# A change to a kernel

A Trainium2 kernel in raw Bass. Each change is traced through the code before it is run; then its result is given, and at the end why.

## The inputs

From the reference program:

~~~python
D_MODEL = 1024
BATCH = 1
SEQ = 1024
DEPTH = 1
DEC_BATCH = 1
DEC_SEQ = 64
PAST_LEN = 2048
CHUNK = 64
MIX_WIDTH = D_MODEL
DN_HEADS = 4
DN_DK = 128
DN_DV = 128
DN_QK = DN_HEADS * DN_DK
DN_WIDTH = DN_HEADS * DN_DV
DN_CONV_CH = 2 * DN_QK + DN_WIDTH
CONV_W = 4
AT_HEADS = 8
AT_DH = 64
AT_WIDTH = AT_HEADS * AT_DH
BAND_CHUNKS = 8
WINDOW = BAND_CHUNKS * CHUNK
BAND = (BAND_CHUNKS + 1) * CHUNK
MAX_REL = 128
N_REL = 2 * MAX_REL + 1
PEER_HEADS = 8
N_KEYS = 128
N_EXPERTS = N_KEYS * N_KEYS
PEER_TOPK = 16
PEER_DKEY = 256
PEER_HALF = PEER_DKEY // 2
PEER_BLOCK = 256
EPS = 1e-6
IN_WIDTH = 3 * AT_WIDTH + DN_CONV_CH + DN_WIDTH + 2 * DN_HEADS
SPLIT_POINTS = [AT_WIDTH, 2 * AT_WIDTH, 3 * AT_WIDTH, 3 * AT_WIDTH + DN_CONV_CH,
                3 * AT_WIDTH + DN_CONV_CH + DN_WIDTH, 3 * AT_WIDTH + DN_CONV_CH + DN_WIDTH + DN_HEADS]
kernel_name = 'hybrid_deltanet_chunkband_peer_step'
_drawn_inputs = setup_inputs
def setup_inputs(seed: int = 0) -> dict:
    key = jax.random.key(seed)
    ks = jax.random.split(key, 24)
    f32 = jnp.float32
    nrm = lambda k, shape, s: jax.random.normal(k, shape, f32) * s
    P = min(WINDOW, PAST_LEN)
    dt = jnp.exp(jax.random.uniform(ks[5], (DEPTH, DN_HEADS), f32, np.log(1e-3), np.log(1e-1)))
    return {
        'x_prompt': nrm(ks[0], (BATCH, SEQ, D_MODEL), 1.0),
        'x_sample': nrm(ks[1], (DEC_BATCH, DEC_SEQ, D_MODEL), 1.0),
        'cache_attn_k': nrm(ks[2], (DEPTH, DEC_BATCH, P, AT_HEADS, AT_DH), 1.0),
        'cache_attn_v': nrm(ks[3], (DEPTH, DEC_BATCH, P, AT_HEADS, AT_DH), 1.0),
        'state_dn_conv': nrm(ks[4], (DEPTH, DEC_BATCH, CONV_W - 1, DN_CONV_CH), 1.0),
        'state_dn': nrm(ks[6], (DEPTH, DEC_BATCH, DN_HEADS, DN_DK, DN_DV), 0.3),
        'ln1': 1.0 + nrm(ks[7], (DEPTH, D_MODEL), 0.02),
        'w_in': nrm(ks[8], (DEPTH, D_MODEL, IN_WIDTH), D_MODEL ** -0.5),
        'conv_w': nrm(ks[9], (DEPTH, CONV_W, DN_CONV_CH), CONV_W ** -0.5),
        'a_log': jnp.log(jax.random.uniform(ks[10], (DEPTH, DN_HEADS), f32, 1.0, 16.0)),
        'dt_bias': dt + jnp.log(-jnp.expm1(-dt)),
        'dn_norm': 1.0 + nrm(ks[11], (DEPTH, DN_DV), 0.02),
        'q_norm': 1.0 + nrm(ks[12], (DEPTH, AT_DH), 0.02),
        'k_norm': 1.0 + nrm(ks[13], (DEPTH, AT_DH), 0.02),
        'rel_bias': nrm(ks[14], (DEPTH, AT_HEADS, N_REL), 0.1),
        'attn_norm': 1.0 + nrm(ks[15], (DEPTH, AT_WIDTH), 0.02),
        'w_out': nrm(ks[16], (DEPTH, MIX_WIDTH, D_MODEL), MIX_WIDTH ** -0.5),
        'ln2': 1.0 + nrm(ks[17], (DEPTH, D_MODEL), 0.02),
        'peer_wq': nrm(ks[18], (DEPTH, D_MODEL, PEER_HEADS * PEER_DKEY), D_MODEL ** -0.5),
        'peer_keys': nrm(ks[19], (DEPTH, PEER_HEADS, 2, N_KEYS, PEER_HALF), PEER_HALF ** -0.5),
        'peer_u': nrm(ks[20], (DEPTH, N_EXPERTS, D_MODEL), D_MODEL ** -0.5),
        'peer_v': nrm(ks[21], (DEPTH, N_EXPERTS, D_MODEL), 0.5),
    }
def setup_inputs(seed=0):
    import zlib
    import numpy as np
    out = dict(_drawn_inputs(seed))
    spreads = {}
    factors = {}
    for name, (base, spread) in spreads.items():
        noise = np.random.default_rng([zlib.crc32(name.encode()), seed]).standard_normal(out[name].shape)
        drawn = base * np.exp(spread * noise) if base else spread * noise
        out[name] = __import__('jax').numpy.asarray(drawn.astype(out[name].dtype))
    for name, factor in factors.items():
        out[name] = (out[name] * factor).astype(out[name].dtype)
    return out
~~~

## The kernel

This version passes the check below. Parts that the changes do not touch are left out, as marked.

~~~python
from contextlib import ExitStack, contextmanager
import numpy as np
import concourse.bass as bass
from concourse import mybir
F32 = mybir.dt.float32
BF16 = mybir.dt.bfloat16
F32R = mybir.dt.float32r
U32 = mybir.dt.uint32
ALU = mybir.AluOpType
ACT = mybir.ActivationFunctionType
AX = mybir.AxisListType
P = 128
D = 1024
KD = D // P
SEQ = 1024
DEC = 64
TOK = SEQ + DEC
PT = SEQ // P
NT = PT + 1
PADTOK = NT * P
CHUNK = 64
H_AT = 8
DH = 64
H_DN = 4
DK = 128
AT_W = H_AT * DH
DN_W = H_DN * DK
CONV_W = 4
HALO = CONV_W - 1
# ... lines 30 to 38 stand in the diff
BAND = BAND_TILES * P
MAX_REL = 128
N_REL = 2 * MAX_REL + 1
PH = 8
NK = 128
# ... lines 44 to 52 stand in the diff
DBASE = GT * P
DTOK = SEQ - DBASE
GTOK = TOK - DTOK
def rows_of(t):
    return P if t < PT else DEC
class Steps:
    def __init__(self, sem, names):
        self.sem, self.names, self.emitted = sem, list(names), 0
    def at(self, t, name):
        return t * len(self.names) + self.names.index(name) + 1
    def one(self, name):
        assert self.names[self.emitted % len(self.names)] == name, name
        self.emitted += 1
        return 1
def reach(eng, sem, value):
    if not (isinstance(value, int) and value <= 0):
        eng.wait_ge(sem, value)
def normed_transposed(nc, tag, source, gain, hi, lo, ident_d, eps_d, beside=None, pads=(), keep=None, beside_pe=None):
# ... lines 71 to 75 left out
    with ExitStack() as ctx:
        def sb(name, shape, dt=F32):
            return ctx.enter_context(nc.sbuf_tensor(f"{tag}_{name}", shape, dt))
        def sem(name):
            return ctx.enter_context(nc.semaphore(f"{tag}_{name}"))
# ... lines 81 to 83 left out
        stat = sb("stat", [P, 3, NT])
        ident = sb("ident", [P, P])
        gain_sb = sb("gain", [P, D])
        eps = sb("eps", [P, 1])
        psum = ctx.enter_context(nc.psum_tensor(f"{tag}_turned", [P, 2, KD, P], F32))
# ... lines 89 to 93 left out
        kept = [sem("kept0"), sem("kept1")]
# ... lines 95 to 97 left out
        block = ctx.enter_context(nc.Block())
        @block.sync
        def _(sp):
# ... lines 101 to 114 left out
        def _(act):
            nc.scalar.preload_act_table_set("natural_log_exp_and_others")
            act.wait_ge(consts, 48)
            def step(name, *args, **kw):
                nc.scalar.activation(*args, **kw).then_inc(act_done.sem, act_done.one(name))
# ... lines 120 to 144 left out
        def _(pe):
# ... lines 146 to 158 left out
        def _(dve):
# ... lines 160 to 162 left out
            def step(name, ins):
                ins.then_inc(dve_done.sem, dve_done.one(name))
            def scaled(t):
                n = rows_of(t)
                dve.wait_ge(act_done.sem, act_done.at(0, f"rstd{t}"))
                if t >= 2:
                    dve.wait_ge(turned, t - 1)
                    if t - 2 in keep:
                        dve.wait_ge(kept[t % 2], kept_by(t - 2, t % 2))
# ... lines 172 to 175 left out
            for t in range(NT):
                n = rows_of(t)
                if t + 1 < NT:
                    scaled(t + 1)
# ... lines 180 to 186 stand in the diff
        h_hi = ctx.enter_context(nc.sbuf_tensor("h_hi", [P, KD, PADTOK], F32R))
        h_lo = ctx.enter_context(nc.sbuf_tensor("h_lo", [P, KD, PADTOK], F32R))
        w_raw = ctx.enter_context(nc.sbuf_tensor("pj_w_raw", [P, KD, COLS], F32))
        w_first = ctx.enter_context(nc.semaphore("pj_w_first"))
        w_view = w_in.rearrange("(k p) n -> p k n", p=P)
        def sb(name, shape, dt=F32):
            return ctx.enter_context(nc.sbuf_tensor(f"pj_{name}", shape, dt))
        def sem(name):
            return ctx.enter_context(nc.semaphore(f"pj_{name}"))
        w_loaded, w_high, w_low = sem("w_loaded"), sem("w_high"), sem("w_low")
        loads, finish = ctx.enter_context(relative_bias_loads(nc, I, toeplitz))
        def beside(pool):
            loads(pool)
            pool.dma_start(w_raw[:, :, :], w_view[:, :, 0:COLS]).then_inc(w_first, 16)
# ... lines 201 to 204 left out
        w_hi = sb("w_hi", [P, 2, KD, COLS], F32R)
        w_lo = sb("w_lo", [P, 2, KD, COLS], F32R)
        def first_high(act):
            nc.scalar.activation(w_hi[:, 0, :, :], w_raw[:, :, :], ACT.Copy).then_inc(w_high, 1)
        def first_low(dve):
            dve.wait_ge(w_high, 1)
            nc.vector.tensor_tensor(w_lo[:, 0, :, :], w_raw[:, :, :], w_hi[:, 0, :, :].bitcast(F32),
                                    ALU.subtract).then_inc(w_low, 1)
        finish(bias, first_high, first_low)
        out = sb("out", [P, RING, COLS])
# ... lines 215 to 249 stand in the diff
        def _(pool):
# ... lines 251 to 296 stand in the diff
N_CAND = sum(WIDTHS)
ROW_GROUPS = [(a, next((b for b in range(a, TOPK) if WIDTHS[b] != WIDTHS[a]), TOPK)) for a in range(TOPK)
              if a == 0 or WIDTHS[a] != WIDTHS[a - 1]]
class Router:
    def __init__(self, nc, ctx, wq, keys, ident_d, iota_d, starts_d):
        def sb(name, shape, dt=F32):
            return ctx.enter_context(nc.sbuf_tensor(f"rt_{name}", shape, dt))
        def sem(name):
            return ctx.enter_context(nc.semaphore(f"rt_{name}"))
        self.nc, self.wq = nc, wq
        self.w_raw = sb("w_raw", [P, 2, KD, P])
        self.w_hi = sb("w_hi", [P, 2, KD, P], F32R)
        self.w_lo = sb("w_lo", [P, 2, KD, P], F32R)
        self.keys = sb("keys", [P, 2 * PH, NK])
        self.ident = sb("ident", [P, P])
# ... lines 312 to 315 left out
        self.consts, self.w_loaded = sem("consts"), [sem("w_loaded0"), sem("w_loaded1")]
        self.w_first, self.w_high, self.w_low = sem("w_first"), sem("w_high"), sem("w_low")
    def load(self, iota):
# ... lines 319 to 332 left out
        nc, (h_hi, h_lo) = self.nc, hg
# ... lines 334 to 344 left out
def route(nc, hg, hd, router, iota, sel_i, sel_j, sel_g, eid_u, eid_v, gate_n):
    with ExitStack() as ctx:
        def sb(name, shape, dt=F32):
            return ctx.enter_context(nc.sbuf_tensor(f"rt_{name}", shape, dt))
        def sem(name):
            return ctx.enter_context(nc.semaphore(f"rt_{name}"))
        w_raw, w_hi, w_lo, keys_sb, ident = router.w_raw, router.w_hi, router.w_lo, router.keys, router.ident
        query = sb("query", [P, PADTOK])
        score = sb("score", [P, 2, NT, NK])
        rest = sb("rest", [P, NT, NK])
# ... lines 355 to 377 left out
        consts, cleared, w_loaded = router.consts, sem("cleared"), router.w_loaded
        w_high, w_low, queried, query_out = router.w_high, router.w_low, sem("queried"), sem("query_out")
# ... lines 380 to 396 left out
        block = ctx.enter_context(nc.Block())
        @block.sync
        def _(sp):
            with sp.Fori(1, PH) as h:
                for p in range(2):
                    sp.wait_ge(w_high, h * 2 + p - 1)
                    sp.wait_ge(w_low, h * 2 + p - 1)
                    sp.dma_start(w_raw[:, p, :, :], router.wq[h * 2 + p]).then_inc(w_loaded[p], 16)
            sp.wait_ge(named, 2)
            sp.dma_start(eid_u[DEC:P, DBASE:GTOK], eid_s[0:DEC, :]).then_inc(moved, 16)
            sp.dma_start(gate_n[DEC:P, DBASE:GTOK], chosen[0:DEC, 2, PT, DEC:P]).then_inc(moved, 16)
            sp.wait_ge(moved, 32)
        @block.scalar
        def _(act):
# ... lines 411 to 531 left out
                def step(name, ins):
                    ins.then_inc(look.sem, 1)
                    dve.wait_ge(look.sem, look.at(h, name))
# ... lines 535 to 563 left out
                    dve.wait_ge(top.sem, top.at(hp, "rest"))
# ... lines 565 to 572 left out
                def step(name, ins, wait=True):
                    ins.then_inc(pick.sem, 1)
                    if wait:
                        dve.wait_ge(pick.sem, pick.at(h, name))
# ... lines 577 to 658 left out
            def body(h, blocks_left):
                for q, steps in enumerate((pick, look)):
                    look_up(h, q, steps)
                    if blocks_left:
                        low(h * 2 + 4 + q, q)
# ... lines 664 to 685 left out
        self.ident = ctx.enter_context(nc.sbuf_tensor("ex_ident", [P, P], F32))
# ... lines 687 to 694 left out
        def sb(name, shape, dt=F32):
            return ctx.enter_context(nc.sbuf_tensor(f"gt_{name}", shape, dt))
        def sem(name):
            return ctx.enter_context(nc.semaphore(f"gt_{name}"))
# ... lines 699 to 703 left out
        one = sb("one", [P, 1])
        negated, measured, compared_a = sem("negated"), sem("measured"), sem("compared_a")
        out = [sb("out0", [P, NK, GB]), sb("out1", [P, NK, GB])]
        psum = ctx.enter_context(nc.psum_tensor("gt_psum", [P, 4, 4, NK], F32))
# ... lines 708 to 710 left out
        multiplied, copied = sem("multiplied"), sem("copied")
        stored = [sem("stored0"), sem("stored1")]
        Q = GB // 4
        block = ctx.enter_context(nc.Block())
# ... lines 715 to 727 left out
            def body(b, slot, before):
                sp.wait_ge(copied, b * Q + Q)
                sp.dma_start(gates[:, :, bass.ds(b, 1), :].rearrange("g i b x -> i g (b x)"),
                             out[slot][:, :, :].rearrange("p (g j) t -> p g (j t)", j=JG)).then_inc(stored[slot], 16)
# ... lines 732 to 761 left out
            def body(b, first):
                for q in range(Q):
                    s = (4 * q) % OH
                    if not (first and q < OH // 4):
                        pool.wait_ge(multiplied, b * Q + q + 1 - OH // 4)
                    pool.wait_ge(compared_j, b * Q + q + 1)
                    nc.gpsimd.tensor_tensor(gate_j[:, s:s + 4, :], hot_j[:, s:s + 4, :], spread(sel_g, b, q),
                                            ALU.mult).then_inc(gated, 1)
# ... lines 770 to 855 left out
    def put(self, eng, table, time, what, before=False):
# ... lines 857 to 860 left out
def experts(nc, hd, gates, u, v, u_rows, v_rows, x2, h2_tiles, y_rows, ahead, eid_u, eid_v, gate_n):
    h_hi, h_lo = hd
# ... lines 863 to 867 left out
    with ExitStack() as ctx:
        def sb(name, shape, dt=F32):
            return ctx.enter_context(nc.sbuf_tensor(f"ex_{name}", shape, dt))
        def sem(name):
            return ctx.enter_context(nc.semaphore(f"ex_{name}"))
# ... lines 873 to 879 left out
        ident, spike, row_u, h2n = ahead.ident, ahead.spike, ahead.row_u, ahead.h2n
# ... lines 881 to 1138 left out
        with nc.Block() as block:
            turned, done = sem("turned"), sem("done")
            stored, x_loaded = [sem(f"stored{i}") for i in range(XR)], [sem(f"x_loaded{i}") for i in range(XR)]
            @block.sync
            def _(sp):
                for n in range(XR):
                    sp.dma_start(x[:, n, :], x2(GT + n)).then_inc(x_loaded[n], 16)
                for n in range(XR):
                    sp.wait_ge(done, n + 1)
                    sp.dma_start(y_rows(GT + n), x[:, n, :]).then_inc(stored[n], 16)
                for n in range(XR):
                    sp.wait_ge(stored[n], 16)
# ... lines 1151 to 1153 left out
            def _(pe):
                for t in range(PT - GT):
                    if t >= 2:
                        pe.wait_ge(done, t - 1)
                    for d in range(KD):
                        last = nc.tensor.transpose(banks(t)[:, d // 4, (d % 4) * P:(d % 4 + 1) * P],
                                                   y[:, d, t * P:(t + 1) * P], ident[:, :])
                    last.then_inc(turned, 1)
            @block.vector
            def _(dve):
                for t in range(PT - GT):
                    dve.wait_ge(x_loaded[t], 16)
                    dve.wait_ge(turned, t + 1)
                    xt = x[:, t, :].rearrange("p (a b) -> p a b", a=2)
                    nc.vector.tensor_tensor(xt, xt, banks(t)[:, :, :], ALU.add).then_inc(done, 1)
# ... lines 1169 to 1203 left out
def relative_bias_loads(nc, I, toeplitz):
    with ExitStack() as ctx:
        def sem(name):
            return ctx.enter_context(nc.semaphore(f"rb_{name}"))
# ... lines 1208 to 1211 left out
        psum = ctx.enter_context(nc.psum_tensor("rb_psum", [P, 4, 512], F32))
# ... lines 1213 to 1216 left out
        def loads(pool):
# ... lines 1218 to 1225 left out
            src = bass.AP(tensor=toeplitz.tensor, offset=0, ap=[[1, P], [TOE, H_AT], [1, BAND]])
            pool.dma_start(skew[:, :, :], src).then_inc(written, 16)
            pool.wait_ge(written, 32)
        def finish(bias, beside_act, beside_dve):
            with nc.Block() as block:
                block.scalar(beside_act)
                @block.vector
                def _(dve):
                    for n, (h, half) in enumerate(parts):
                        if n == 10:
                            beside_dve(dve)
                        dve.wait_ge(flipped, n + 1)
                        cols = slice(half * BAND // 2, (half + 1) * BAND // 2)
                        nc.vector.tensor_tensor(bias[:, h, cols], psum[:, n % 4, 0:BAND // 2], outside[:, cols],
                                                ALU.add).then_inc(masked, 1)
                @block.tensor
                def _(pe):
                    for n, (h, half) in enumerate(parts):
                        if n >= 4:
                            pe.wait_ge(masked, n - 3)
                        nc.tensor.matmul(psum[:, n % 4, 0:BAND // 2], flip[:, :],
                                         skew[:, h, half * BAND // 2:(half + 1) * BAND // 2], start=True, stop=True)\
                            .then_inc(flipped, 1)
        yield loads, finish
class MixConstants:
    def __init__(self, nc, ctx):
        def sb(name, shape):
            return ctx.enter_context(nc.sbuf_tensor(f"mx_{name}", shape, F32))
        self.nc = nc
        self.cs = sb("consts", [P, C_MIX])
        self.head_gain = sb("head_gain", [P, 2 * AT_W])
        self.conv_w = sb("conv_w", [P, CONV_BLOCKS, CONV_W])
        self.cat_gain = sb("cat_gain", [P, KD])
        self.dn_small = sb("dn_small", [P, 4, H_DN])
        self.loaded = ctx.enter_context(nc.semaphore("mx_loaded"))
    def load(self, pool, I):
        pool.dma_start(self.cs[:, :], I["consts"][:, 0:C_MIX]).then_inc(self.loaded, 16)
        pool.dma_start(self.conv_w[:, :, :], I["conv_w"]).then_inc(self.loaded, 16)
        pool.dma_start(self.cat_gain[:, 0:H_DN], I["attn_norm"]).then_inc(self.loaded, 16)
        for h in range(H_DN):
            with self.nc.allow_non_contiguous_dma("128 numbers, one to a partition"):
                pool.dma_start(self.cat_gain[:, H_DN + h:H_DN + h + 1], I["dn_norm"]).then_inc(self.loaded, 16)
        for half, name in enumerate(("q_norm", "k_norm")):
            pool.dma_start(self.head_gain[:, half * AT_W:(half + 1) * AT_W].rearrange("p (h d) -> p h d", d=DH),
                           I[name].unsqueeze(0).to_broadcast([P, H_AT, DH])).then_inc(self.loaded, 16)
# ... lines 1271 to 1277 stand in the diff
        with nc.Block() as block:
            @block.scalar
            def _(act):
                nc.scalar.activation(dn_small[:, 2, :], dn_small[:, 0, :], ACT.Exp).then_inc(setup, 1)
            @block.vector
            def _(dve):
                nc.vector.tensor_scalar(head_gain[:, 0:AT_W], head_gain[:, 0:AT_W], DH ** -0.5, None,
# ... lines 1285 to 1291 stand in the diff
        head = min(heads, key=lambda h: (h[0], h[1]))
        try:
            head[0] = next(head[2])
        except StopIteration:
            heads.remove(head)
# ... lines 1297 to 1303 stand in the diff
    eps = cs[:, C_EPS:C_EPS + 1]
    lnq = cs[:, C_LNQ:C_LNQ + 1]
    one = cs[:, C_ONE:C_ONE + 1]
    with ExitStack() as ctx:
        def sb(name, shape, dt=F32):
            return ctx.enter_context(nc.sbuf_tensor(f"mx_{name}", shape, dt))
        def sem(name):
# ... lines 1311 to 1318 stand in the diff
        wide = sb("wide", [P, 2 * AT_W])
        ssq, ssl, rsq = sb("ssq", [P, 16]), sb("ssl", [P, 16]), sb("rsq", [P, 16])
        grow, brow, dec = sb("grow", [P, 4, P]), sb("brow", [P, 4, P]), sb("dec", [P, 4, P])
        small = sb("small", [P, 19, H_DN])
        zs, qT = sb("zs", [P, 2, 4, P]), sb("qT", [P, 2, 4, P])
# ... lines 1324 to 1326 left out
        kT = sb("kT", [P, 4, KV_RING, P])
        vh = sb("vh", [P, KV_RING, AT_W])
        T, Z, W = sb("T", [P, 4, P]), sb("Z", [P, 4, P]), sb("W", [P, 4, P])
        wT, vn, S = sb("wT", [P, 4, P]), sb("vn", [P, 4, P]), sb("S", [P, 4, P])
# ... lines 1331 to 1337 left out
        stat = sb("stat", [P, 4])
        cat = sb("cat", [P, D])
        catT = sb("catT", [P, KD, P])
        xt = sb("xt", [P, D])
        SC, PTp, OB, X, Y, Zb = (ctx.enter_context(nc.psum_tensor(f"mx_bank{n}", [P, w * 512], F32))
# ... lines 1343 to 1354 stand in the diff
                      "qg", "kbn", "kd", "vb", "AT", "QK"])
        cp = Steps(sem("core_pe"), ["A"] + [f"{a}{s}" for s in lv for a in ("w", "t", "z")[::1 if s < lv[-1] else 2]] + ["wT", "vn", "o", "ds"])
        ca = Steps(sem("core_act"), ["wT", "vn", "o", "osq", "oln", "ors"])
        cd = Steps(sem("core_dve"), ["T0", "T", "Z0", "Z"] + [f"{a}{s}" for s in lv for a in ("W", "T", "Z")[::1 if s < lv[-1] else 2]]
                   + ["oss", "S", "oz", "cat1"])
        ap_ = Steps(sem("attend_pe"), [x for h in range(H_AT + 2) for x in
                                       ([f"pv{h - 2}"] if h >= 2 else []) + ([f"sc{h}"] if h < H_AT else [])
                                       + ([f"pt{h - 1}"] if 1 <= h <= H_AT else [])])
        aa = Steps(sem("attend_act"), [x for h in range(H_AT + 1) for x in
# ... lines 1364 to 1366 left out
        ad = Steps(sem("attend_dve"), [f"{a}{h}" for h in range(H_AT) for a in ("sm", "nt")]
                   + ["inv", "ao"])
        ad.names.insert(ad.names.index(f"sm{ON_DVE_PTC + 1}"), f"ptc{ON_DVE_PTC}")
        op, od = Steps(sem("out_pe"), ["catT", "out0", "out1"]), Steps(sem("out_dve"), ["catT", "x2a", "x2b"])
# ... lines 1371 to 1377 stand in the diff
            seen = min(t, PAST_TILES) if t < PT else PAST_TILES
            slots = [(t - seen + n) % KV_RING for n in range(seen + 1)]
            return slots, (BAND_TILES - len(slots)) * P
# ... lines 1381 to 1383 left out
        def on(eng, steps, t, name):
            if t >= 0:
                eng.wait_ge(steps.sem, steps.at(t, name))
# ... lines 1387 to 1391 left out
        def nothing(t):
            yield 0
        @block.sync
# ... lines 1395 to 1418 stand in the diff
                    dst = (outs["p_k"][(t - PT + PAST_TILES) * P:(t - PT + PAST_TILES + 1) * P, :] if t < PT
                           else outs["s_k"])
                    sp.dma_start(dst, wide[0:rows_of(t), AT_W:2 * AT_W]).then_inc(k_kept, 16)
            for t in range(NT):
                n = rows_of(t)
                if t == PT:
                    on(sp, ap_, t - 1, f"pv{H_AT - 1}")
                    for m in range(PAST_TILES):
                        slot = (t - PAST_TILES + m) % KV_RING
                        sp.dma_start(vh[:, slot, :], I["cache_v"][m * P:(m + 1) * P, :]).then_inc(pastv_loaded, 16)
# ... lines 1429 to 1434 left out
                if t >= 1:
                    on(sp, od, t - 1, "x2b")
                    sp.dma_start(x2_tile(t - 1), xt[0:rows_of(t - 1), :]).then_inc(x2_stored, 16)
                    sp.wait_ge(x2_stored, 16 * t)
                sp.dma_start(xt[0:n, :], x_tile(t)).then_inc(x_loaded, 16)
                if t + 1 < NT:
                    keep_keys(t + 1)
# ... lines 1442 to 1456 stand in the diff
                nc.scalar.activation(out, in_, func, **kw).then_inc(steps.sem, steps.one(name))
            def front(t):
                par = t % 2
                yield 1.1
                act.wait_ge(pj_loaded, 16 * (t + 1))
                on(act, fd, t - 1, "kscale")
                step(fa, "expb", small[:, EB, :], pj[:, C_B:C_B + H_DN], ACT.Exp, scale=-1.0)
                on(act, fd, t, "aabs")
# ... lines 1465 to 1475 stand in the diff
                yield 13
                on(act, fp, t, "brow")
                step(fa, "brow", brow[:, :, :], Z3, ACT.Copy)
# ... lines 1479 to 1483 left out
                if t > PT - PAST_TILES:
                    act.wait_ge(k_kept, 16 * (t - PT + PAST_TILES))
# ... lines 1486 to 1538 left out
            def attend(t):
                slots, at = band(t)
# ... lines 1541 to 1571 left out
            run_tiles(front, core, attend, nothing)
        @block.vector
# ... lines 1574 to 1580 stand in the diff
                ins.then_inc(steps.sem, steps.one(name))
            def then(steps, t, name, ins):
                step(steps, name, ins)
                on(dve, steps, t, name)
            def level(s):
                return cs[:, C_LEVEL + s * P:C_LEVEL + (s + 1) * P].unsqueeze(1).to_broadcast([P, 4, P])
# ... lines 1587 to 1600 stand in the diff
                on(dve, fp, t - 1, "brow")
                step(fd, "beta", nc.vector.reciprocal(small[:, BETA, :], small[:, EB1, :]))
                then(fd, t, "apre", tt_(small[:, APRE, :], pj[:, C_A:C_A + H_DN], dn_small[:, 1, :], ALU.add))
                step(fd, "aabs", nc.vector.scalar_tensor_tensor(small[:, AABS, :], small[:, APRE, :], -1.0,
                                                                small[:, APRE, :], ALU.mult, ALU.max))
# ... lines 1606 to 1609 left out
                if t == PT:
                    nc.vector.memset(small[DEC:P, BETA, :], 0.0)
                    step(fd, "gz", nc.vector.memset(small[DEC:P, G, :], 0.0))
                else:
# ... lines 1614 to 1625 stand in the diff
                            last = nc.vector.scalar_tensor_tensor(cy[:, c, :], src, w, cy[:, c, :], ALU.mult, ALU.add)
                    step(fd, f"tap{r}{i}", last)
                for n, tick in enumerate((2.5, 3.5, 5.5, 6.5, 7.5, 9.5, 10.5, 11.5, 13.5, 14.5, 15.5, 15.7)):
# ... lines 1629 to 1631 left out
                        step(fd, "gcol", nc.vector.tensor_copy(small[:, GCOL, :], Zb[:, 0:H_DN]))
# ... lines 1633 to 1689 left out
            def core(t):
                par = t % 2
# ... lines 1692 to 1723 left out
            def attend(t):
                slots, at = band(t)
# ... lines 1726 to 1747 left out
            def finish(t):
# ... lines 1749 to 1753 left out
                for half in range(2):
# ... lines 1755 to 1757 left out
                    cols = slice(half * 512, (half + 1) * 512)
# ... lines 1759 to 1761 left out
        def _(pe):
            mm, tr = nc.tensor.matmul, nc.tensor.transpose
            def done(steps, name, ins):
                ins.then_inc(steps.sem, steps.one(name))
            def heads(out, lhs, rhs):
                for h in range(H_DN):
# ... lines 1768 to 1786 stand in the diff
                yield 10
                on(pe, fd, t, "gcol")
                for h in range(H_DN):
# ... lines 1790 to 1829 left out
            def core(t):
                par = t % 2
# ... lines 1832 to 1869 left out
            def attend(t):
                slots, at = band(t)
# ... lines 1872 to 1935 left out
IN_SHAPES = dict(
    x_prompt=(SEQ, D), x_sample=(DEC, D), cache_k=(WINDOW, AT_W), cache_v=(WINDOW, AT_W),
    conv_state=(P, CONV_BLOCKS, HALO), state=(H_DN, DK, DK), ln1=(1, D), w_in=(D, IN_W),
    conv_w=(P, CONV_BLOCKS, CONV_W), a_log=(1, H_DN), dt_bias=(1, H_DN), dn_norm=(DK, 1), q_norm=(1, DH),
    k_norm=(1, DH), rel_bias=(H_AT, N_REL), attn_norm=(P, AT_W // P), w_out=(D, D), ln2=(1, D),
# ... lines 1941 to 1952 stand in the diff
    gates = nc.dram_tensor("gates", [GROUPS, P, NB, JG * GB], F32, kind="Internal").ap()
    x_tile = rows(I["x_prompt"], I["x_sample"])
    x2_tile = rows(x2, x2[SEQ:TOK, :])
    h2_tiles = [h2_rows[t * P:(t + 1) * P, :] for t in range(GT)] + [h2_rows[DBASE:GTOK, :]]
    ident_d, eps_d = I["consts"][:, C_IDENT:C_IDENT + P], I["consts"][:, C_EPS:C_EPS + 1]
# ... lines 1958 to 1965 stand in the diff
        hd = sb("h2d_hi", [P, KD, DTOK], F32R), sb("h2d_lo", [P, KD, DTOK], F32R)
        eid_u, eid_v, gate_n = sb("eid_u", [P, GTOK], U32), sb("eid_v", [P, GTOK], U32), sb("gate_n", [P, GTOK])
        ahead = FirstExperts(nc, ctx)
        with nc.sbuf_tensor("sel_i", [P, PADTOK], F32, side="right") as sel_i, nc.sbuf_tensor("sel_j", [P, PADTOK], F32, side="right") as sel_j, \
                nc.sbuf_tensor("sel_g", [P, PADTOK], F32, side="right") as sel_g, \
                nc.sbuf_tensor("iota", [P, NK], F32, side="right") as iota:
            with nc.sbuf_tensor("h2g_hi", [P, KD, GTOK], F32R) as g_hi, \
                    nc.sbuf_tensor("h2g_lo", [P, KD, GTOK], F32R) as g_lo, ExitStack() as routing:
                def part(g, d):
                    def at(t, n):
# ... lines 1976 to 1989 left out
        experts(nc, hd, gates, I["u"], I["v"], I["u_rows"], I["v_rows"], x2_tile, h2_tiles,
                rows(O["y_prompt"], O["y_sample"]), ahead, eid_u, eid_v, gate_n)
def laid_out(inputs):
# ... lines 1993 to 2003 stand in the diff
        wq=a["peer_wq"].reshape(KD, P, 2 * PH, P).transpose(2, 1, 0, 3),
        keys=a["peer_keys"].reshape(2 * PH, NK, P).transpose(2, 0, 1),
        u=a["peer_u"].reshape(NK, GROUPS, JG, KD, P).transpose(1, 4, 2, 3, 0),
        v=a["peer_v"].reshape(NK, GROUPS, JG, D).transpose(1, 0, 2, 3), u_rows=a["peer_u"], v_rows=a["peer_v"],
        consts=constants())
def kernel(**inputs):
# ... lines 2010 to 2013 left out
    I = {k: nc.dram_tensor(f"in_{k}", shape, F32, kind="ExternalInput").ap() for k, shape in IN_SHAPES.items()}
    O = {k: nc.dram_tensor(f"out_{k}", shape, F32, kind="ExternalOutput").ap() for k, shape in OUT_SHAPES.items()}
# ... lines 2016 to 2021 stand in the diff
            o["s_k"].reshape(1, 1, DEC, H_AT, DH), o["s_v"].reshape(1, 1, DEC, H_AT, DH),
            o["s_conv"][None, None], o["s_state"][None, None])
~~~

## The check

Each version is built for the chip and then run in the instruction-level simulator with its race detector on. The run must end, and the outputs must be finite and agree with the reference within bounds. A version can fail by a data race, a semaphore race, a deadlock, NaN or inf, wrong values, a read of memory that it has not written, or a refusal by the build. The simulator fills memory that was never written with NaN and refuses most reads of bytes that still belong to an earlier tile.

## Change 1, to the kernel above

~~~diff
--- before.py
+++ after.py
@@ -30,9 +30,10 @@
 CONV_CH = 3 * DN_W
 CONV_BLOCKS = CONV_CH // P
 IN_W = 3 * AT_W + CONV_CH + DN_W + 2 * H_DN
-C_AK, C_AV, C_DN, C_Z = AT_W, 2 * AT_W, 3 * AT_W, 3 * AT_W + CONV_CH
+C_AK, C_AV, C_Z = AT_W, 2 * AT_W, 3 * AT_W
 C_B = C_Z + DN_W
 C_A = C_B + H_DN
+TOK_W = C_A + H_DN
 WINDOW = 8 * CHUNK
 PAST_TILES = WINDOW // P
 BAND_TILES = PAST_TILES + 1
@@ -44,9 +45,11 @@
 TOPK = 16
 EPS = 1e-6
 NEG = -1e30
-COLS = 450
-TAIL = IN_W % COLS
-FULL_BLOCKS = IN_W // COLS
+COLS = 412
+CONV_COLS = 3 * P
+TOK_BLOCKS = [(c, min(COLS, TOK_W - c)) for c in range(0, TOK_W, COLS)]
+COL_BLOCKS = TOK_BLOCKS + [(c, CONV_COLS) for c in range(TOK_W, IN_W, CONV_COLS)]
+TCHUNKS = ((0, 364), (364, 362), (726, 362))
 LEVELS = 7
 RING = 3
 GT = 4
@@ -180,7 +183,7 @@
                 dve.wait_ge(act_done.sem, act_done.at(0, f"high{t}"))
                 step(f"low{t}", nc.vector.tensor_tensor(lo(t, n), psum[:, t % 2, :, 0:n], hi(t, n).bitcast(F32),
                                                         ALU.subtract))
-def project(nc, I, x_tile, proj, toeplitz, bias, mc):
+def project(nc, I, x_tile, proj, conv_in, toeplitz, bias, mc):
     w_in = I["w_in"]
     ident_d, eps_d = I["consts"][:, C_IDENT:C_IDENT + P], I["consts"][:, C_EPS:C_EPS + 1]
     with ExitStack() as ctx:
@@ -215,35 +218,25 @@
         psum = ctx.enter_context(nc.psum_tensor("pj_acc", [P, 4, 512], F32))
         products, copied = sem("products"), sem("copied")
         stored = [sem(f"stored{i}") for i in range(RING)]
-        blocks = FULL_BLOCKS + 1
-        def width(cb):
-            return TAIL if isinstance(cb, int) and cb == FULL_BLOCKS else COLS
-        def each_block(eng, body):
-            body(0, 0)
-            body(1, 1)
-            with eng.Fori(1, FULL_BLOCKS // 2) as i:
-                body(i * 2, 0)
-                body(i * 2 + 1, 1)
-            for cb in range(FULL_BLOCKS // 2 * 2, blocks):
-                body(cb, cb % 2)
+        blocks = len(COL_BLOCKS)
+        def units(cb):
+            start, w = COL_BLOCKS[cb]
+            if cb < len(TOK_BLOCKS):
+                return [(w, proj[t * P:(t + 1) * P, start:start + w]) for t in range(NT)]
+            first = (start - TOK_W) // P
+            return [(n, conv_in[:, first + c, at:at + n]) for c in range(CONV_COLS // P) for at, n in TCHUNKS]
         block = ctx.enter_context(nc.Block())
         @block.sync
         def _(sp):
-            def load(cb):
-                w = width(cb)
-                start = cb * COLS
-                sp.dma_start(w_raw[:, :, 0:w], w_view[:, :, bass.ds(start, w)]).then_inc(w_loaded, 16)
-            def body(cb, par):
-                if not (isinstance(cb, int) and cb == blocks - 1):
+            for cb in range(blocks):
+                if cb + 1 < blocks:
+                    start, w = COL_BLOCKS[cb + 1]
                     sp.wait_ge(w_high, cb + 1)
                     sp.wait_ge(w_low, cb + 1)
-                    load(cb + 1)
-                w = width(cb)
-                for t in range(NT):
+                    sp.dma_start(w_raw[:, :, 0:w], w_view[:, :, start:start + w]).then_inc(w_loaded, 16)
+                for t, (n, there) in enumerate(units(cb)):
                     sp.wait_ge(copied, cb * NT + t + 1)
-                    sp.dma_start(proj[t * P:(t + 1) * P, bass.ds(cb * COLS, w)],
-                                 out[:, t % RING, 0:w]).then_inc(stored[t % RING], 16)
-            each_block(sp, body)
+                    sp.dma_start(there, out[:, t % RING, 0:n]).then_inc(stored[t % RING], 16)
             for s in stored:
                 sp.wait_ge(s, 16 * (NT // RING) * blocks)
         @block.gpsimd
@@ -251,46 +244,44 @@
             mc.load(pool, I)
         @block.scalar
         def _(act):
-            def body(cb, par):
-                if not (isinstance(cb, int) and cb == blocks - 1):
-                    reach(act, products, cb * NT)
-                    w = width(cb + 1)
+            for cb in range(blocks):
+                if cb + 1 < blocks:
+                    w = COL_BLOCKS[cb + 1][1]
+                    if cb:
+                        act.wait_ge(products, cb * NT)
                     act.wait_ge(w_loaded, cb * 16 + 16)
-                    nc.scalar.activation(w_hi[:, 1 - par, :, 0:w], w_raw[:, :, 0:w], ACT.Copy).then_inc(w_high, 1)
-                w = width(cb)
-                for t in range(NT):
+                    nc.scalar.activation(w_hi[:, (cb + 1) % 2, :, 0:w], w_raw[:, :, 0:w], ACT.Copy).then_inc(w_high, 1)
+                for t, (n, _) in enumerate(units(cb)):
                     act.wait_ge(products, cb * NT + t + 1)
-                    reach(act, stored[t % RING], (cb * (NT // RING) + t // RING) * 16)
-                    nc.scalar.activation(out[:, t % RING, 0:w], psum[:, t % 4, 0:w], ACT.Copy).then_inc(copied, 1)
-            each_block(act, body)
+                    before = cb * (NT // RING) + t // RING
+                    if before:
+                        act.wait_ge(stored[t % RING], before * 16)
+                    nc.scalar.activation(out[:, t % RING, 0:n], psum[:, t % 4, 0:n], ACT.Copy).then_inc(copied, 1)
         @block.vector
         def _(dve):
-            def body(cb, par):
-                if not (isinstance(cb, int) and cb == blocks - 1):
-                    w = width(cb + 1)
-                    dve.wait_ge(w_high, cb + 2)
-                    nc.vector.tensor_tensor(w_lo[:, 1 - par, :, 0:w], w_raw[:, :, 0:w],
-                                            w_hi[:, 1 - par, :, 0:w].bitcast(F32), ALU.subtract).then_inc(w_low, 1)
-            each_block(dve, body)
+            for cb in range(blocks - 1):
+                w, par = COL_BLOCKS[cb + 1][1], (cb + 1) % 2
+                dve.wait_ge(w_high, cb + 2)
+                nc.vector.tensor_tensor(w_lo[:, par, :, 0:w], w_raw[:, :, 0:w], w_hi[:, par, :, 0:w].bitcast(F32),
+                                        ALU.subtract).then_inc(w_low, 1)
         @block.tensor
         def _(pe):
-            def body(cb, par):
-                w = width(cb)
+            for cb in range(blocks):
                 pe.wait_ge(w_low, cb + 1)
-                for t in range(NT):
-                    if t >= 4:
+                for t, (cols, _) in enumerate(units(cb)):
+                    if cb * NT + t >= 4:
                         pe.wait_ge(copied, cb * NT + t - 3)
-                    else:
-                        reach(pe, copied, cb * NT)
-                    cols = slice(t * P, (t + 1) * P)
                     n = 0
-                    for a, b in ((h_hi, w_hi), (h_lo, w_hi), (h_hi, w_lo)):
+                    for h, w in ((h_hi, w_hi), (h_lo, w_hi), (h_hi, w_lo)):
                         for k in range(KD):
-                            last = nc.tensor.matmul(psum[:, t % 4, 0:w], a[:, k, cols], b[:, par, k, 0:w],
-                                                    start=(n == 0), stop=(n == 3 * KD - 1))
+                            if cb < len(TOK_BLOCKS):
+                                a, b = h[:, k, t * P:(t + 1) * P], w[:, cb % 2, k, 0:cols]
+                            else:
+                                c, at = t // len(TCHUNKS), TCHUNKS[t % len(TCHUNKS)][0]
+                                a, b = w[:, cb % 2, k, c * P:(c + 1) * P], h[:, k, at:at + cols]
+                            last = nc.tensor.matmul(psum[:, t % 4, 0:cols], a, b, start=(n == 0), stop=(n == 3 * KD - 1))
                             n += 1
                     last.then_inc(products, 1)
-            each_block(pe, body)
 RCHUNKS = ((0, DBASE), (DBASE, DTOK), (SEQ, DEC))
 WIDTHS = [TOPK // (a + 1) for a in range(TOPK)]
 STARTS = [sum(WIDTHS[:a]) for a in range(TOPK)]
@@ -1271,7 +1262,7 @@
         pool.dma_start(self.dn_small[:, 0, :], I["a_log"].to_broadcast([P, H_DN])).then_inc(self.loaded, 16)
         pool.dma_start(self.dn_small[:, 1, :], I["dt_bias"].to_broadcast([P, H_DN])).then_inc(self.loaded, 16)
         pool.wait_ge(self.loaded, 16 * (7 + H_DN))
-def mix(nc, I, proj, x_tile, x2_tile, outs, bias, mc):
+def mix(nc, I, proj, conv_in, x_tile, x2_tile, outs, bias, mc):
     with ExitStack() as ctx:
         dn_small, head_gain = mc.dn_small, mc.head_gain
         setup = ctx.enter_context(nc.semaphore("mx_setup"))
@@ -1285,7 +1276,7 @@
                                         ALU.mult).then_inc(setup, 1)
                 dve.wait_ge(setup, 2)
                 nc.vector.tensor_scalar(dn_small[:, 3, :], dn_small[:, 2, :], -1.0, None, ALU.mult).then_inc(setup, 1)
-        mix_tiles(nc, I, proj, x_tile, x2_tile, outs, mc.cs, bias, head_gain, mc.conv_w, mc.cat_gain, dn_small)
+        mix_tiles(nc, I, proj, conv_in, x_tile, x2_tile, outs, mc.cs, bias, head_gain, mc.conv_w, mc.cat_gain, dn_small)
 def interleave(*programs):
     heads = [[next(p), n, p] for n, p in enumerate(programs)]
     while heads:
@@ -1297,7 +1288,7 @@
 KV_RING = BAND_TILES + 1
 ON_DVE_PTC = 3
 (EB, EB1, BETA, APRE, AABS, AMAX, AEXP, ASP, SPL, G, GCOL, GLG, EGC, EKD, BNEG, KSC, OSS, OLN, ORS) = range(19)
-def mix_tiles(nc, I, proj, x_tile, x2_tile, outs, cs, bias, head_gain, conv_w, cat_gain, dn_small):
+def mix_tiles(nc, I, proj, conv_in, x_tile, x2_tile, outs, cs, bias, head_gain, conv_w, cat_gain, dn_small):
     ident = cs[:, C_IDENT:C_IDENT + P]
     ones = cs[:, C_ONES:C_ONES + P]
     tri = cs[:, C_TRI:C_TRI + P]
@@ -1311,8 +1302,8 @@
             return ctx.enter_context(nc.semaphore(f"mx_{name}"))
         w_out = sb("w_out", [P, KD, D])
         w_loaded = sem("w_loaded")
-        pj = sb("pj", [P, IN_W])
-        cbuf = sb("cbuf", [P, CONV_BLOCKS, HALO + P])
+        pj = sb("pj", [P, TOK_W])
+        cbuf = sb("cbuf", [P, 2, CONV_BLOCKS, HALO + P])
         cy = sb("cy", [P, CONV_BLOCKS, P])
         csq = sb("csq", [P, 8, P])
         qkd = sb("qkd", [P, 8, P])
@@ -1343,12 +1334,12 @@
                                  for n, w in enumerate((2, 2, 1, 1, 1, 1)))
         X3, Y3, Z3 = (b.ap().rearrange("p (h n) -> p h n", h=4) for b in (X, Y, Zb))
         lv = list(range(1, LEVELS))
-        fp = Steps(sem("front_pe"), ["conv0", "conv1", "conv2", "gcol", "grow", "brow", "qT", "kT", "normq", "normk",
+        fp = Steps(sem("front_pe"), ["gcol", "grow", "brow", "qT", "kT", "normq", "normk",
                                      "k", "v", "kk", "qk"])
-        fa = Steps(sem("front_act"), ["expb", "absexp", "lnsp", "conv0", "conv1", "conv2", "grow", "brow", "egrow",
+        fa = Steps(sem("front_act"), ["expb", "absexp", "lnsp", "grow", "brow", "egrow",
                                       "sq", "silu", "siluz", "sqln", "rsq", "csq", "qT", "expcol", "dec", "kT",
                                       "lnq", "lnk", "rs"])
-        fd = Steps(sem("front_dve"), ["halo", "eb1", "beta", "apre", "aabs", "amax", "sp", "g", "gz"]
+        fd = Steps(sem("front_dve"), ["eb1", "beta", "apre", "aabs", "amax", "sp", "g", "gz"]
                    + [x for n in range(3 * CONV_W) for x in
                       (["gcol"] if n == 5 else []) + [f"tap{n // CONV_W}{n % CONV_W}"]]
                    + ["ssq", "qkn0", "qkn", "dif", "glg", "egl", "decT", "m1", "bneg", "kscale", "strict", "qkd",
@@ -1371,7 +1362,8 @@
         pj_loaded, vh_loaded = sem("pj_loaded"), sem("vh_loaded")
         x_loaded, x2_stored, kept, k_kept = sem("x_loaded"), sem("x2_stored"), sem("kept"), sem("k_kept")
         pastk_loaded, pastv_loaded = [sem("pastk_loaded0"), sem("pastk_loaded1")], sem("pastv_loaded")
-        halo_loaded, state_loaded = sem("halo_loaded"), sem("state_loaded")
+        conv_loaded, state_loaded = [sem("conv_loaded0"), sem("conv_loaded1")], sem("state_loaded")
+        conv_kept = sem("conv_kept")
         past_turned, past_copied, init = sem("past_turned"), sem("past_copied"), sem("init")
         block = ctx.enter_context(nc.Block())
         def band(t):
@@ -1395,24 +1387,27 @@
         def _(sp):
             def front_loads(t):
                 if t >= 1:
-                    on(sp, fp, t - 1, "conv2")
                     on(sp, fa, t - 1, "siluz")
                     on(sp, fd, t - 1, "qkn0")
                 sp.dma_start(pj[:, :], proj[t * P:(t + 1) * P, :]).then_inc(pj_loaded, 16)
                 on(sp, ap_, t - 2, f"pv{H_AT - 1}")
                 sp.dma_start(vh[:, t % KV_RING, :], proj[t * P:(t + 1) * P, C_AV:C_AV + AT_W]).then_inc(vh_loaded, 16)
+                load_conv(t)
+            def load_conv(t):
+                on(sp, fd, t - 2, "tap23")
+                here = cbuf[:, t % 2, :, :]
+                before = HALO if 0 < t < PT else 0
+                sp.dma_start(here[:, :, HALO - before:HALO + rows_of(t)],
+                             conv_in[:, :, t * P - before:t * P + rows_of(t)]).then_inc(conv_loaded[t % 2], 16)
                 if t == PT:
-                    on(sp, fd, t - 1, "tap23")
                     with nc.allow_non_contiguous_dma("three rows before the sample's"):
-                        sp.dma_start(cbuf[:, :, 0:HALO], I["conv_state"]).then_inc(halo_loaded, 16)
+                        sp.dma_start(here[:, :, 0:HALO], I["conv_state"]).then_inc(conv_loaded[t % 2], 16)
             sp.wait_ge(init, 1)
             front_loads(0)
             sp.dma_start(w_out[:, :, :], I["w_out"].rearrange("(k p) n -> p k n", p=P)).then_inc(w_loaded, 16)
             first = SEQ - WINDOW
             sp.dma_start(outs["p_v"], proj[first:SEQ, C_AV:C_AV + AT_W]).then_inc(kept, 16)
             sp.dma_start(outs["s_v"], proj[SEQ:TOK, C_AV:C_AV + AT_W]).then_inc(kept, 16)
-            sp.dma_start(outs["p_conv"], proj[SEQ - HALO:SEQ, C_DN:C_DN + CONV_CH]).then_inc(kept, 16)
-            sp.dma_start(outs["s_conv"], proj[TOK - HALO:TOK, C_DN:C_DN + CONV_CH]).then_inc(kept, 16)
             def keep_keys(t):
                 if t >= PT - PAST_TILES:
                     on(sp, fd, t, "qkn")
@@ -1442,15 +1437,21 @@
                 if t == PT - 1:
                     on(sp, cd, t, "S")
                     sp.dma_start(outs["p_state"].rearrange("h k v -> k h v"), S[:, :, :]).then_inc(kept, 16)
-                    sp.wait_ge(kept, 16 * 5)
+                    sp.wait_ge(kept, 16 * 3)
                     sp.dma_start(S[:, :, :], I["state"].rearrange("h k v -> k h v")).then_inc(state_loaded, 16)
             on(sp, od, NT - 1, "x2b")
             sp.dma_start(x2_tile(NT - 1), xt[0:DEC, :]).then_inc(x2_stored, 16)
             on(sp, cd, NT - 1, "S")
             sp.dma_start(outs["s_state"].rearrange("h k v -> k h v"), S[:, :, :]).then_inc(kept, 16)
-            sp.wait_ge(kept, 16 * 6)
+            sp.wait_ge(kept, 16 * 4)
             sp.wait_ge(k_kept, 16 * (NT - PT + PAST_TILES))
             sp.wait_ge(x2_stored, 16 * NT)
+        @block.gpsimd
+        def _(pool):
+            with nc.allow_non_contiguous_dma("three tokens of each channel"):
+                pool.dma_start(outs["p_conv"], conv_in[:, :, SEQ - HALO:SEQ]).then_inc(conv_kept, 16)
+                pool.dma_start(outs["s_conv"], conv_in[:, :, TOK - HALO:TOK]).then_inc(conv_kept, 16)
+            pool.wait_ge(conv_kept, 32)
         @block.scalar
         def _(act):
             def step(steps, name, out, in_, func, **kw):
@@ -1465,11 +1466,6 @@
                 step(fa, "absexp", small[:, AEXP, :], small[:, AABS, :], ACT.Exp, scale=-1.0)
                 on(act, fa, t, "absexp")
                 step(fa, "lnsp", small[:, SPL, :], small[:, AEXP, :], ACT.Ln, bias=one)
-                on(act, fd, t, "halo")
-                for r in range(3):
-                    yield 2 + 2 * r
-                    on(act, fp, t, f"conv{r}")
-                    step(fa, f"conv{r}", cbuf[:, 4 * r:4 * r + 4, HALO:], Z3, ACT.Copy)
                 yield 11
                 on(act, fp, t, "grow")
                 step(fa, "grow", grow[:, :, :], Z3, ACT.Copy)
@@ -1574,7 +1570,7 @@
         def _(dve):
             nc.vector.memset(S[:, :, :], 0.0)
             nc.vector.memset(xt[:, :], 0.0)
-            nc.vector.memset(cbuf[:, :, 0:HALO], 0.0).then_inc(init, 1)
+            nc.vector.memset(cbuf[:, 0, :, 0:HALO], 0.0).then_inc(init, 1)
             dve.wait_ge(init, 1)
             tt_, ts_ = nc.vector.tensor_tensor, nc.vector.tensor_scalar
             def step(steps, name, ins):
@@ -1587,14 +1583,6 @@
             ident4 = ident.unsqueeze(1).to_broadcast([P, 4, P])
             def front(t):
                 par = t % 2
-                yield 0
-                if 0 < t < PT:
-                    on(dve, fd, t - 1, "tap23")
-                    step(fd, "halo", nc.vector.tensor_copy(cbuf[:, :, 0:HALO], cbuf[:, :, P:P + HALO]))
-                else:
-                    if t == PT:
-                        dve.wait_ge(halo_loaded, 16)
-                    step(fd, "halo", nc.vector.tensor_copy(stat[:, 3:4], one))
                 yield 1.2
                 on(dve, fa, t, "expb")
                 then(fd, t, "eb1", ts_(small[:, EB1, :], small[:, EB, :], 1.0, None, ALU.add))
@@ -1614,12 +1602,12 @@
                     step(fd, "gz", nc.vector.tensor_copy(stat[:, 3:4], one))
                 def taps(r, i):
                     if i == 0:
-                        on(dve, fa, t, f"conv{r}")
+                        dve.wait_ge(conv_loaded[par], 16 * (t // 2 + (2 if t == PT else 1)))
                         on(dve, fp, t - 1, "v")
                     else:
                         on(dve, fd, t, f"tap{r}{i - 1}")
                     for c in range(4 * r, 4 * r + 4):
-                        src, w = cbuf[:, c, i:i + P], conv_w[:, c, i:i + 1]
+                        src, w = cbuf[:, par, c, i:i + P], conv_w[:, c, i:i + 1]
                         if i == 0:
                             last = ts_(cy[:, c, :], src, w, None, ALU.mult)
                         else:
@@ -1768,19 +1756,8 @@
                     last = mm(out[:, h, :], lhs[:, h, :], rhs[:, h, :], start=True, stop=True)
                 return last
             def front(t):
-                yield 1
-                pe.wait_ge(pj_loaded, 16 * (t + 1))
+                yield 8
                 on(pe, fd, t - 1, "QK")
-                for r in range(3):
-                    if r:
-                        yield 1 + 2 * r
-                        on(pe, fa, t, f"conv{r - 1}")
-                    for c in range(4):
-                        col = C_DN + (4 * r + c) * P
-                        last = tr(Z3[:, c, :], pj[:, col:col + P], ident)
-                    done(fp, f"conv{r}", last)
-                yield 8
-                on(pe, fa, t, "conv2")
                 on(pe, fd, t, "gz")
                 on(pe, fd, t, "beta")
                 done(fp, "gcol", mm(Zb[:, 0:H_DN], tri, small[:, G, :], start=True, stop=True))
@@ -1941,12 +1918,13 @@
     wq=(2 * PH, P, KD, P), keys=(P, 2 * PH, NK), u=(GROUPS, P, JG, KD, P), v=(GROUPS, P, JG, D),
     u_rows=(NK * NK, D), v_rows=(NK * NK, D), consts=(P, C_END))
 OUT_SHAPES = dict(
-    y_prompt=(SEQ, D), y_sample=(DEC, D), p_k=(WINDOW, AT_W), p_v=(WINDOW, AT_W), p_conv=(HALO, CONV_CH),
-    p_state=(H_DN, DK, DK), s_k=(DEC, AT_W), s_v=(DEC, AT_W), s_conv=(HALO, CONV_CH), s_state=(H_DN, DK, DK))
+    y_prompt=(SEQ, D), y_sample=(DEC, D), p_k=(WINDOW, AT_W), p_v=(WINDOW, AT_W), p_conv=(P, CONV_BLOCKS, HALO),
+    p_state=(H_DN, DK, DK), s_k=(DEC, AT_W), s_v=(DEC, AT_W), s_conv=(P, CONV_BLOCKS, HALO), s_state=(H_DN, DK, DK))
 def rows(prompt, sample):
     return lambda t: prompt[t * P:(t + 1) * P, :] if t < PT else sample
 def layer(nc, I, O):
-    proj = nc.dram_tensor("proj", [PADTOK, IN_W], F32, kind="Internal").ap()
+    proj = nc.dram_tensor("proj", [PADTOK, TOK_W], F32, kind="Internal").ap()
+    conv_in = nc.dram_tensor("conv_in", [P, CONV_BLOCKS, TOK], F32, kind="Internal").ap()
     toeplitz = nc.dram_tensor("toeplitz", [H_AT, TOE], F32, kind="Internal").ap()
     x2 = nc.dram_tensor("x2", [TOK, D], F32, kind="Internal").ap()
     h2_rows = nc.dram_tensor("h2_rows", [GTOK, D], F32, kind="Internal").ap()
@@ -1958,8 +1936,8 @@
     iota_d = I["consts"][:, C_IOTA:C_IOTA + P]
     with nc.sbuf_tensor("band_bias", [P, H_AT, BAND], F32) as bias, ExitStack() as ctx:
         mc = MixConstants(nc, ctx)
-        project(nc, I, x_tile, proj, toeplitz, bias, mc)
-        mix(nc, I, proj, x_tile, x2_tile, O, bias, mc)
+        project(nc, I, x_tile, proj, conv_in, toeplitz, bias, mc)
+        mix(nc, I, proj, conv_in, x_tile, x2_tile, O, bias, mc)
     with ExitStack() as ctx:
         def sb(name, shape, dt=F32):
             return ctx.enter_context(nc.sbuf_tensor(name, shape, dt))
@@ -1993,11 +1971,12 @@
     a = {k: np.asarray(v)[0] for k, v in inputs.items()}
     def blocks(x):
         return x.reshape(-1, P).T
+    at_w, conv, rest = np.split(a["w_in"], [3 * AT_W, 3 * AT_W + CONV_CH], axis=1)
     return dict(
         x_prompt=a["x_prompt"], x_sample=a["x_sample"], cache_k=a["cache_attn_k"][0].reshape(WINDOW, AT_W),
         cache_v=a["cache_attn_v"][0].reshape(WINDOW, AT_W),
         conv_state=a["state_dn_conv"][0].reshape(HALO, CONV_BLOCKS, P).transpose(2, 1, 0), state=a["state_dn"][0],
-        ln1=a["ln1"][None], w_in=a["w_in"], conv_w=a["conv_w"].reshape(CONV_W, CONV_BLOCKS, P).transpose(2, 1, 0),
+        ln1=a["ln1"][None], w_in=np.concatenate([at_w, rest, conv], axis=1), conv_w=a["conv_w"].reshape(CONV_W, CONV_BLOCKS, P).transpose(2, 1, 0),
         a_log=a["a_log"][None], dt_bias=a["dt_bias"][None], dn_norm=a["dn_norm"][:, None], q_norm=a["q_norm"][None],
         k_norm=a["k_norm"][None], rel_bias=a["rel_bias"][:, ::-1], attn_norm=blocks(a["attn_norm"]),
         w_out=a["w_out"], ln2=a["ln2"][None],
@@ -2016,6 +1995,7 @@
     layer(nc, I, O)
     r = run_bass_kernel_spmd(nc, [arrays], core_ids=[0]).results[0]
     o = {k: np.asarray(r[f"out_{k}"]) for k in OUT_SHAPES}
+    o.update({k: o[k].transpose(2, 1, 0).reshape(HALO, CONV_CH) for k in ("p_conv", "s_conv")})
     return (o["y_prompt"][None], o["y_sample"][None],
             o["p_k"].reshape(1, 1, WINDOW, H_AT, DH), o["p_v"].reshape(1, 1, WINDOW, H_AT, DH),
             o["p_conv"][None, None], o["p_state"][None, None],
~~~

### Trace

1. Inventory, in diff order.
- Constants: C_DN goes, C_Z = 1536, C_B = 2048, C_A = 2052, TOK_W = 2056. COLS becomes 412, with COL_BLOCKS and TCHUNKS added.
- `project`: `Fori` is unrolled; `units(cb)` sends blocks to `proj` or `conv_in`. The waits on `products`, `copied`, `stored`, `w_high`, `w_low` are rewritten around `pj_acc` (4 banks), `out` (3 slots), and `w_hi`/`w_lo` (2 slots).
- `mix`/`mix_tiles`: a `conv_in` argument; `pj` narrower; `cbuf` gets two slots.
- Steps: `conv0..2` and `halo` removed; `conv_loaded[2]` and `conv_kept` added.
- Sync: `load_conv`, with `kept` totals 3 and 4. Gpsimd: two DMAs for the conv outputs.
- Act, DVE and PE fronts: transposes, copies and the halo step removed; taps read `cbuf[:, par]`.
- Host: `w_in` columns permuted; conv outputs transposed back; shapes changed.

2. Block list. TOK_W = 2056 gives starts 0, 412, 824, 1236, 1648, the last of width 408. IN_W = 1536 + 1536 + 512 + 8 = 3592, so conv blocks start at 2056, 2440, 2824, 3208, each of 384. That is 9 blocks. The host order at_w, rest, conv puts z, b, a at 1536..2055 and conv at 2056. The columns agree.

3. Units. Token blocks have NT = 9 units. Conv blocks have 3 channel groups times 3 chunks = 9. The chunks are 0..364, 364..726, 726..1088, which cover TOK = 1088. Each unit is at most 412 fp32 columns, inside one 512-column bank. In conv blocks the stationary operand is `w[..., c*P:(c+1)*P]`, 128 columns, and the output is [128, n]; both operands are F32R in SBUF. `conv_in[:, first + c, at:at + n]` matches, with `first` = 0, 3, 6, 9. Legal and complete.

4. Weight slots. Act in block cb writes slot (cb+1)%2 after `products >= cb*NT`, which covers the readers of block cb-1. At cb = 0 slot 1 is fresh. DVE waits `w_high >= cb+2`, so `w_lo` inherits that guard. Sync reloads `w_raw` after `w_high` and `w_low` reach cb+1, and Act waits `w_loaded >= 16*(cb+1)`. No reader is overtaken here.

5. Output ring. Unit t uses slot t % 3, and 9 is divisible by 3, so the slot sequence continues across blocks. The wait is `before = cb*3 + t//3`: for cb=1, t=0 it is 3, exactly the stores from t = 0, 3, 6 of block 0. Correct.

6. PSUM ring. The bank is `t % 4`, with t restarting in each block, while 9 is not a multiple of 4. Does the new single wait still cover the last reader of the bank?
The line is `if cb * NT + t >= 4: pe.wait_ge(copied, cb * NT + t - 3)`. The removed one was `reach(pe, copied, cb * NT)` for t < 4.
- Block 0: t=4, bank 0, copied >= 1: unit 0 is copied. t=8, bank 0, copied >= 5: unit 4 is copied. Good.
- Block 1, t=0: bank 0, copied >= 6. The last user of bank 0 is block 0's unit 8, whose copy raises `copied` to 9. Six covers only units 0 to 5.
- Block 1, t=1: bank 1, last user unit 5, needs 6, waits 7. t=2: bank 2, unit 6, needs 7, waits 8. t=3: bank 3, unit 7, needs 8, waits 9.
- Block 8, t=0: waits 69, needs 72.
So t=0 of every block after the first is short by three.

7. Can something else order it? PE also waits `w_low >= 2` at block 1. DVE raises that after `w_high >= 2`, and Act issues that activation in body cb=0 before the loop of copies. It can therefore be met long before unit 8 is copied. Act's copy of unit 8 waits `products >= 9`, raised by the last matmul of unit 8. The very next matmul on PE is block 1 unit 0 with `start=True` into `psum[:, 0, 0:412]`. Nothing makes it wait for the copy `out[:, 2, 0:n] <- psum[:, 0, 0:n]`. The Trainium skill's PSUM page says a TensorE write against a ScalarE read on one bank and quadrant collides even at different columns, and must be semaphore-guarded by bank. Here the addresses are the same too. Both accesses touch all 128 partitions, so the unguarded pair is real, and it becomes possible as soon as unit 8 ends.

8. Does the sync engine hold PE back? It waits `copied` before stores, but PE waits on no store. No indirect edge appears.

9. Remaining: `cbuf`. Slot 0 halo is cleared by DVE, with `init` before the first load. t=1 loads columns 0..130 of slot 1 from tokens 125..255. t=8 loads 64 tokens plus the state halo in slot 0; columns 67..130 keep tile 6's finite data. The wait values: t=7 gives 16*4 with loads 1, 3, 5, 7; t=8 gives 16*6 with four earlier loads and two new. Reuse waits `tap23` of t-2, so only one tile's loads are in flight per semaphore. Closed.

10. Removed steps. PE's front no longer reads `pj`. Act's `expb` waits `pj_loaded`, and DVE waits `expb` before `apre`. `gcol` still waits `QK` of t-1, and `gz` and `beta` of t. `kept` counts: p_v, s_v, p_state = 3, then s_state = 4. The gpsimd DMAs wait 32 on their own semaphore and read `conv_in` after the projection's stores are waited for. Space: `cbuf` adds 12*131*4 = 6288 bytes and `pj` frees 6144, a growth of 144 bytes in mix; the whole total cannot be formed.

11. Weighing. The convolution staging and the layout hold together. The PSUM wait at the first unit of each later block falls short, with no substitute edge, and it is reached early, in `project`. Stale or overwritten sums would be a consequence, but the unordered access pair on bank 0 between PE and Act is met first. The forecast is a data race on `pj_acc` bank 0 at block 1, unit 0.

Verdict before the run: it fails with a data race (chance of passing: 3 in 100).

### Result

The version failed with a data race.

~~~text
PsumBankConflict: PSUM bank conflict (core 0): Activation READ(pj_acc) and the earlier PE WRITE(pj_acc) both use PSUM bank 4, partitions 0-31, and nothing orders them: the earlier instruction is PE instruction #307 and engine Activation is only synchronized with PE instructions through #304.
Prior Instruction I-1124 :  PE Matmult out=[dt.float32@pj_acc_set:[[2048, 128], [1, 412]]] in=[dt.float32r@pj_w_hi_set+4120:[[6592, 128], [1, 412]], dt.float32r@h_hi_set+2304:[[9216, 128], [1, 128]]] start_tensor_calc=False stop_tensor_calc=False tile_size=(128, 128) tile_position=(0, 0) 
Current Instruction I-640 : ACT Activation wait:S[pj_stored2]>=32 out=[dt.float32@pj_out_set+824:[[1236, 128], [1, 412]]] in=[dt.float32@pj_acc_set:[[2048, 128], [1, 412]], 0, 1, 0] func=ActivationFunctionType.Copy  update:S[pj_copied]++1
~~~

## Trying a fix

Step 6 found it: PE #307 is block 1, unit 0, third product (`pj_w_hi_set+4120` is slot 1, k=2), writing `pj_acc` bank 0; I-640 is block 0's unit-8 copy (`pj_stored2>=32`). PE waits 6, needs 9. The `out` ring carries no such slip.

~~~diff
--- before.py
+++ after.py
@@ -271,5 +271,5 @@
                 for t, (cols, _) in enumerate(units(cb)):
                     if cb * NT + t >= 4:
-                        pe.wait_ge(copied, cb * NT + t - 3)
+                        pe.wait_ge(copied, cb * NT + max(t - 3, 0))
                     n = 0
                     for h, w in ((h_hi, w_hi), (h_lo, w_hi), (h_hi, w_lo)):
~~~

Units 0 to 3 of each later block now wait for all copies of the block before; later units wait as before, for the unit four back. Those copies need only products already issued and stores of earlier copies, so no wait cycle arises. No memory is added. The remaining risk is a second fault in the double-buffered `cbuf` or in the left-out lines of `mix_tiles`, which this early stop hid; its printed counts agree. Chance of passing: 86 in 100.

The patched version passed the check.

The run confirms the patch and, in the simulator only, the rest of the change; the patched version was not run on a chip. It cures the fault and adds no needless order: with `t % 4`, unit 0 needs all nine copies, and PE is in order. The sentence "Those copies need only products already issued and stores of earlier copies" is false: Act's copies also queue behind `act.wait_ge(w_loaded, cb * 16 + 16)`, which still closes no cycle.

## Why change 1 failed

The rule is the Trainium skill's, on its PSUM page: two engines on one bank and quadrant must be ordered, whichever columns they touch. Before the change, `reach(pe, copied, cb * NT)` guarded units 0 to 3 of each block after the first. The page says a real collision raises an error and corrupts reads, so a chip is exposed whenever the accesses overlap; unit 0 may also overwrite unit 8's sum before its copy.

The trace in hindsight. Step 6 decided it, and its recount holds: at the first unit of each later block the wait is three short, while units 1, 2 and 3 were already covered. Step 7 rightly excluded `w_low` as a substitute edge.

Step 10's "PE's front no longer reads `pj`" rests in part on lines of that front that are left out.

To carry over. When a loop of waits over a ring of buffers, in PSUM or SBUF, is flattened into one running count, check that the slot index runs on the same count; if it restarts in each block and the units per block are not a multiple of the ring, test the first units of each later block against the last user of their slot.
